# A change to a kernel

A Trainium2 kernel in Tile for eight cores. Each change is traced through the code before it is run; then its result is given, and at the end why.

## The inputs

From the reference program:

~~~python
D_MODEL = 1024
BATCH = 1
SEQ = 1024
DEPTH = 1
GRID_W = 64
CTX_LEN = 256
N_MIXERS = 2
M_HEADS = 4
M_DV = D_MODEL // M_HEADS
M_DK = M_DV // 2
M_CHUNK = 128
M_PROJ = 2 * M_HEADS * M_DK + 2 * M_HEADS * M_DV + 4 * M_HEADS
F_GROUPS = 8
F_GROUP_DIM = D_MODEL // F_GROUPS
FFN_DIM = 2816
CONV_W = 3
EPS = 1e-6
kernel_name = "hybrid_mlstm_fourier_dit_block"
_drawn_inputs = setup_float32
def setup_float32(seed: int = 0) -> dict:
    key = jax.random.key(0)
    ks = jax.random.split(key, 24)
    D, F = D_MODEL, FFN_DIM
    NA = (DEPTH + N_MIXERS - 1) // N_MIXERS
    NB = DEPTH // N_MIXERS
    nrm = jax.random.normal
    x = nrm(ks[0], (BATCH, SEQ, D), jnp.float32)
    c = nrm(ks[1], (BATCH, D), jnp.float32)
    ctx = nrm(ks[2], (BATCH, CTX_LEN, D), jnp.float32)
    c_ctx = nrm(ks[3], (D,), jnp.float32)
    ada_w = nrm(ks[4], (DEPTH, D, 6 * D), jnp.float32) * D ** -0.5
    ada_b = 0.02 * nrm(ks[5], (DEPTH, 6 * D), jnp.float32)
    pre_mix_g = 1.0 + 0.05 * nrm(ks[6], (DEPTH, D), jnp.float32)
    post_mix_g = 1.0 + 0.05 * nrm(ks[7], (DEPTH, D), jnp.float32)
    pre_ffn_g = 1.0 + 0.05 * nrm(ks[8], (DEPTH, D), jnp.float32)
    post_ffn_g = 1.0 + 0.05 * nrm(ks[9], (DEPTH, D), jnp.float32)
    ffn_up_w = nrm(ks[10], (DEPTH, D, 2 * F), jnp.float32) * D ** -0.5
    ffn_conv_w = nrm(ks[11], (DEPTH, CONV_W, F), jnp.float32) * CONV_W ** -0.5
    ffn_conv_b = 0.02 * nrm(ks[12], (DEPTH, F), jnp.float32)
    ffn_down_w = nrm(ks[13], (DEPTH, F, D), jnp.float32) * F ** -0.5
    m_in_w = nrm(ks[14], (NA, D, M_PROJ), jnp.float32) * D ** -0.5
    lin_b = 0.02 * nrm(ks[15], (NA, M_PROJ - 4 * M_HEADS), jnp.float32)
    f_base = jnp.linspace(3.0, 6.0, M_HEADS, dtype=jnp.float32)
    gn = 0.1 * nrm(ks[16], (NA, 4, M_HEADS), jnp.float32)
    gate_b = gn + jnp.stack([jnp.zeros_like(f_base), f_base, jnp.zeros_like(f_base), f_base])[None]
    m_in_b = jnp.concatenate([lin_b, gate_b.reshape(NA, 4 * M_HEADS)], axis=-1)
    m_norm_g = 1.0 + 0.05 * nrm(ks[17], (NA, M_HEADS * M_DV), jnp.float32)
    m_out_w = nrm(ks[18], (NA, M_HEADS * M_DV, D), jnp.float32) * (M_HEADS * M_DV) ** -0.5
    f_out_w = nrm(ks[19], (NB, D, D), jnp.float32) * D ** -0.5
    f_out_b = 0.02 * nrm(ks[20], (NB, D), jnp.float32)
    return {"x": x, "c": c, "ctx": ctx, "c_ctx": c_ctx,
            "ada_w": ada_w, "ada_b": ada_b,
            "pre_mix_g": pre_mix_g, "post_mix_g": post_mix_g,
            "pre_ffn_g": pre_ffn_g, "post_ffn_g": post_ffn_g,
            "ffn_up_w": ffn_up_w, "ffn_conv_w": ffn_conv_w, "ffn_conv_b": ffn_conv_b,
            "ffn_down_w": ffn_down_w,
            "m_in_w": m_in_w, "m_in_b": m_in_b, "m_norm_g": m_norm_g, "m_out_w": m_out_w,
            "f_out_w": f_out_w, "f_out_b": f_out_b}
def setup_float32(seed=0):
    import zlib
    import numpy as np
    out = dict(_drawn_inputs(seed))
    spreads = {}
    factors = {'ffn_conv_b': 7.751}
    for name, (base, spread) in spreads.items():
        noise = np.random.default_rng([zlib.crc32(name.encode()), seed]).standard_normal(out[name].shape)
        drawn = base * np.exp(spread * noise) if base else spread * noise
        out[name] = __import__('jax').numpy.asarray(drawn.astype(out[name].dtype))
    for name, factor in factors.items():
        out[name] = (out[name] * factor).astype(out[name].dtype)
    return out
def setup_inputs():
    return {k: jnp.asarray(v).astype(jnp.bfloat16) for k, v in setup_float32(0).items()}
~~~

## The kernel

This version passes the check below. Parts that the changes do not touch are left out, as marked.

~~~python
import concourse.bass as bass
from concourse import libnrt, mybir
AX = ("core_a", "core_b", "hbm")
BF = mybir.dt.bfloat16
F32 = mybir.dt.float32
ACT = mybir.ActivationFunctionType
ALU = mybir.AluOpType
AXX = mybir.AxisListType.X
EPS = 1e-6
NEG = -1e30
def input_shard_spec():
    return {
        "c": (None, AX),
        "c_ctx": (AX,),
        "ada_w": (None, AX, None),
    }
def kernel(tc, ins, outs):
    nc = tc.nc
    out = outs[0]
    V, S, G, T = nc.vector, nc.scalar, nc.gpsimd, nc.tensor
    ds = bass.ds
    pid = nc.partition_id()
    hd = pid // 2
    par = pid % 2
    partner = hd * 2 + par * (-1) + 1
# ... lines 26 to 29 left out
    ) as psp, tc.psum_pool(name="pacc", bufs=1) as pacc:
        def ps(shape, dtype=F32):
            return psp.tile(shape, dtype, name="ps", tag="ps")
        def st(shape, dtype, name, tag=None):
            return sb.tile(shape, dtype, name=name, tag=tag or name)
        S.preload_act_table_set("natural_log_exp_and_others")
        adaw = st([128, 6144], BF, "adaw")
        nc.sync.dma_start(out=adaw[:, 0:2048], in_=ins["ada_w"][0, :, 0:2048])
        c2 = st([128, 2], BF, "c2")
        S.dma_start(out=c2[:, 0:1], in_=ins["c"][0].unsqueeze(1))
        S.dma_start(out=c2[:, 1:2], in_=ins["c_ctx"][:].unsqueeze(1))
        xx = [st([128, 2, 2, 1024], BF, f"xx{n}", tag=f"w{n}") for n in range(3)]
        xt = [xx[i // 2][:, 0, i % 2] for i in range(6)]
        xs = [xx[i // 2][:, 1, i % 2] for i in range(6)]
        for i in range(4):
            nc.sync.dma_start(
# ... lines 46 to 51 left out
        vr2 = st([88, 128], BF, "vr2")
        def rows(ap):
            return ap.rearrange("(a b) -> a b", b=128)
        S.dma_start(out=vr[0:48, :], in_=rows(ins["ada_b"][0]))
        S.dma_start(out=vr[48:56, :], in_=rows(ins["pre_mix_g"][0]))
        idf = st([128, 128], F32, "idf")
        G.memset(idf[:], 1.0)
        G.affine_select(out=idf[:], in_=idf[:], compare_op=ALU.is_equal, fill=0.0, base=0, pattern=[[-1, 128]], channel_multiplier=1)
        idb = st([128, 128], BF, "idb")
# ... lines 61 to 65 left out
        onesb = st([1, 128], BF, "onesb")
# ... lines 67 to 71 left out
        brow = st([1, 516], BF, "brow")
        b16 = st([1, 16], BF, "b16")
        G.dma_start(out=b16[:], in_=b_in[0:1, 3072:3088])
        G.dma_start(out=brow[:, 0:256], in_=b_in[0:1, ds(hd * 256 + 1024, 256)])
        G.dma_start(out=brow[:, 260:516], in_=b_in[0:1, ds(hd * 256 + 2048, 256)])
        G.dma_start(out=vr[82:83, :], in_=b_in[0:1, ds(hd * 128, 128)])
        G.dma_start(out=vr[83:84, :], in_=b_in[0:1, ds(hd * 128 + 512, 128)])
        for row, name in [(56, "pre_ffn_g"), (64, "post_mix_g"), (72, "post_ffn_g")]:
            S.dma_start(out=vr[row : row + 8, :], in_=rows(ins[name][0]))
        S.dma_start(out=vr[80:82, :], in_=rows(ins["m_norm_g"][0, ds(hd * 256, 256)]))
# ... lines 82 to 85 left out
        msk = st([128, 2, 128], BF, "msk")
        def rsq(o, i, scale):
            G.tensor_scalar(out=o, in0=i, scalar1=scale, scalar2=EPS, op0=ALU.mult, op1=ALU.add)
            G.tensor_tensor(o, o, mhalf[:, 0 : o.shape[1]], op=ALU.pow)
        w3 = w_in[0].rearrange("(k p) n -> p k n", p=128)
        gw16 = st([128, 8, 16], BF, "gw16")
        wkk = st([128, 8, 128], BF, "wkk")
        wq = st([128, 8, 128], BF, "wq")
        wv = st([128, 8, 260], BF, "wv")
        wo = st([128, 8, 256], BF, "wo")
        wout = [st([128, 4, 1024], BF, f"wout{i}", tag=f"w{9 + i}") for i in range(2)]
        xr = st([128, 1024], BF, "xr")
        u3 = ins["ffn_up_w"][0].rearrange("(k p) n -> p k n", p=128)
        d3 = ins["ffn_down_w"][0].rearrange("(f p) n -> p f n", p=128)
        pieces = []
        for g in range(6):
            pieces += [("u", 2 * g)] + ([("u", 2 * g + 1)] if g < 5 else [])
            if g > 0:
                pieces.append(("d", g - 1))
        pieces.append(("d", 5))
        slots = [f"w{i}" for i in (0, 1, 2, 3, 4, 5, 6, 7, 8, 9, 10, 0, 1, 2, 3, 4, 5)]
        fw = {}
        def load(n, gate=None):
            kind, q = pieces[n]
            t = st([128, 4096], BF, f"fw{n}", tag=slots[n])
            if gate is not None:
                V.tensor_copy(t[0:1, 0:1], gate)
                V.tensor_copy(t[0:1, 2048:2049], gate)
            if kind == "u":
                v = t[:].rearrange("p (a k n) -> p a k n", a=2, k=8)
                for a in range(2):
                    nc.sync.dma_start(out=v[:, a], in_=u3[:, :, a * 2816 + q * 256 : a * 2816 + q * 256 + 256])
            else:
                v = t[:].rearrange("p (f n) -> p f n", n=1024)
                for h in range(2 if q < 5 else 1):
                    nc.sync.dma_start(out=v[:, 2 * h : 2 * h + 2], in_=d3[:, 4 * q + 2 * h : 4 * q + 2 * h + 2, :])
            fw[(kind, q)] = v
        adas = st([128, 96], F32, "adas")
        adr1 = st([128, 8, 32], F32, "adr1")
        adr2 = st([128, 8, 64], F32, "adr2")
        mx = st([128, 2], F32, "mx")
        mall = st([128, 8, 2], F32, "mall")
        stx = st([128, 258], BF, "stx")
        stall = st([128, 8, 258], BF, "stall")
        yT = st([128, 2, 512], BF, "yT")
# ... lines 131 to 137 left out
        ) as cc:
            sems = list(cc.sems)
            def bcast(o, i, **kw):
                s = sems.pop(0)
                inc = cc.remote_dma_broadcast_einops(o, i, remote_sem=s, **kw)
                cc.wait_inc(s, inc, acquire=[o])
# ... lines 144 to 148 left out
            V.tensor_tensor(csil[:], c2[:], ce[:], op=ALU.mult)
            pa = ps([128, 32])
            for ct in range(16):
                T.matmul(pa[:, 2 * ct : 2 * ct + 2], lhsT=adaw[:, ct * 128 : (ct + 1) * 128], rhs=csil[:], start=True, stop=True)
            V.tensor_copy(adas[:, 0:32], pa[:, 0:32])
            bcast(adr1[:], adas[:, 0:32], repeat="R p f -> S p R f")
            V.tensor_copy(gw16[0:1, 0, 0:1], adas[0:1, 0:1])
            nc.sync.dma_start(out=gw16[:], in_=w3[:, :, 3072:3088])
            nc.sync.dma_start(out=wv[:, :, 0:256], in_=w3[:, :, ds(hd * 256 + 1024, 256)])
            nc.sync.dma_start(out=wq[:], in_=w3[:, :, ds(hd * 128, 128)])
            nc.sync.dma_start(out=wkk[:], in_=w3[:, :, ds(hd * 128 + 512, 128)])
            nc.sync.dma_start(out=adaw[:, 2048:6144], in_=ins["ada_w"][0, :, 2048:6144])
            nc.sync.dma_start(out=wo[:], in_=w3[:, :, ds(hd * 256 + 2048, 256)])
            G.dma_start(out=vr2[0:66, :], in_=ins["ffn_conv_w"][0].rearrange("j (a b) -> (j a) b", b=128))
            G.dma_start(out=vr2[66:88, :], in_=rows(ins["ffn_conv_b"][0]))
            wo3 = ins["m_out_w"][0].rearrange("(k p) n -> p k n", p=128)
            for i in range(2):
                nc.sync.dma_start(out=wout[i][:], in_=wo3[:, 4 * i : 4 * i + 4, :])
            nc.sync.dma_start(out=xr[0:64, :], in_=x[0, ds(pid * 64, 64), :])
            nc.sync.dma_start(out=xr[64:128, :], in_=x[0, ds(hd * (-128) + par * 64 + 896, 64), :])
            for n in range(3):
                load(n)
            pv = ps([128, 128], BF)
            T.transpose(pv[:], vr[:], idb[:])
            vt = st([128, 128], F32, "vt")
            V.tensor_copy(vt[:], pv[:])
            b16v = b16[:].rearrange("p (g h) -> p g h", h=4)
            V.tensor_copy(brow[:, 256:258].unsqueeze(2), b16v[:, ds(par * 2, 2), ds(hd, 1)])
            V.tensor_copy(brow[:, 258:260].unsqueeze(2), b16v[:, ds(par * (-2) + 2, 2), ds(hd, 1)])
            ss = st([128, 6], F32, "ss")
            rs = st([128, 6], F32, "rs")
            junk = st([128, 1024], BF, "junk")
            junk2 = st([128, 1024], BF, "junk2")
            order = [2, 3, 4, 5, 0, 1]
            for n, i in enumerate(order):
                if n % 2 == 0:
                    S.activation(junk[:], xt[i], ACT.Square, accum_out=ss[:, i : i + 1])
                else:
                    V.scalar_tensor_tensor(junk2[:], in0=xt[i], scalar=1.0, in1=xt[i], op0=ALU.mult, op1=ALU.mult, accum_out=ss[:, i : i + 1])
                    lo = order[n - 1]
                    rsq(rs[:, lo : lo + 2], ss[:, lo : lo + 2], 1.0 / 1024)
            for i in order:
                V.tensor_scalar_mul(xs[i], xt[i], rs[:, i : i + 1])
            ptx = [ps([128, 2, 512], BF) for _ in range(4)]
            for i in range(4):
                for k in range(8):
                    T.transpose(ptx[k // 2][:, k % 2, i * 128 : (i + 1) * 128], xs[2 + i][:, k * 128 : (k + 1) * 128], idb[:])
            ptc = [pacc.tile([128, 4, 256], BF, name="ptc", tag=f"acc{i}") for i in range(2)]
            for i in range(2):
                for k in range(8):
                    T.transpose(ptc[k // 4][:, k % 4, i * 128 : (i + 1) * 128], xs[i][:, k * 128 : (k + 1) * 128], idb[:])
            pb = [ps([128, 260]), ps([128, 256])]
            T.matmul(pb[0][:], lhsT=onesb[:], rhs=brow[:, 0:260], start=True, stop=True)
            T.matmul(pb[1][:], lhsT=onesb[:], rhs=brow[:, 260:516], start=True, stop=True)
            bb = st([128, 516], F32, "bb")
            S.copy(bb[:, 0:260], pb[0][:])
            S.copy(bb[:, 260:516], pb[1][:])
            mod = st([128, 48, 2], F32, "mod")
            V.tensor_reduce(out=mod[:, 0:16, :].rearrange("p a b -> p (a b)"), in_=adr1[:].rearrange("p r f -> p f r"), axis=AXX, op=ALU.add)
            B1 = st([128, 8, 2], F32, "B1")
            A1 = st([128, 8, 2], F32, "A1")
# ... lines 210 to 213 left out
            hxT = st([128, 8, 768], BF, "hxT")
            def affine(o, i, a, b, act):
                if act:
                    S.activation(o, i, ACT.Identity, scale=a, bias=b)
                else:
                    V.tensor_scalar(out=o, in0=i, scalar1=a, scalar2=b, op0=ALU.mult, op1=ALU.add)
            kk = (0, 2, 1, 3, 4, 6, 5, 7)
            for k in kk:
                affine(hxT[:, k, 256:768], ptx[k // 2][:, k % 2, :], A1[:, k, 0:1], B1[:, k, 0:1], k // 2 % 2)
# ... lines 223 to 230 left out
            V.memset(vv[:, :, 256:257], 1.0)
            def vmm(p, i, k):
                T.matmul(p[:], lhsT=hxT[:, k, i * 128 : (i + 1) * 128], rhs=wv[:, k, :], start=(k == 0), stop=(k == 7))
            def vevac(p, i):
                V.tensor_tensor(lz[:, :, i], p[:, 256:258], bb[:, 256:258], op=ALU.add)
                if i >= 2:
                    V.tensor_tensor(lz[:, :, 11 - i], p[:, 258:260], bb[:, 258:260], op=ALU.add)
                V.tensor_tensor(vv[:, i, 0:256], p[:, 0:256], bb[:, 0:256], op=ALU.add)
# ... lines 239 to 254 left out
            def oproj(j):
                p = ps([128, 256])
                for k in range(8):
                    T.matmul(p[:], lhsT=hxT[:, k, 256 + j * 128 : 384 + j * 128], rhs=wo[:, k, :], start=(k == 0), stop=(k == 7))
                V.tensor_tensor(sg[:, j, :], p[:], bb[:, 260:516], op=ALU.add)
                S.activation(sg[:, j, :], sg[:, j, :], ACT.Tanh, scale=0.5)
            lf = st([128, 10], F32, "lf")
            V.scalar_tensor_tensor(lf[:], in0=z, scalar=-1.0, in1=z, op0=ALU.mult, op1=ALU.max)
            S.activation(lf[:], lf[:], ACT.Exp, scale=-1.0)
            ln = S.activation(lf[:], lf[:], ACT.Ln, bias=1.0)
# ... lines 265 to 297 left out
            dm = st([128, 8], F32, "dm")
            def diag(d):
                pd = ps([128, 4, 128])
                for j in range(4):
                    col = 2 + j if d == 0 else 6 + j
                    T.matmul(pd[:, j, :], lhsT=ab[:, col : col + 1].to_broadcast([128, 128]), rhs=idb[:], start=True, stop=False)
                    T.matmul(pd[:, j, :], lhsT=idb[:], rhs=msk[:, 1 - d, :], start=False, stop=True)
                V.tensor_reduce(out=dm[:, 4 * d : 4 * d + 4], in_=pd[:], axis=AXX, op=ALU.max)
# ... lines 306 to 322 left out
            M = st([128, 8], F32, "M")
# ... lines 324 to 334 left out
            pgc = st([128, 2, 8], BF, "pgc")
            pgb = st([128, 2, 1024], BF, "pgb")
            vt2 = st([128, 88], F32, "vt2")
            ng = st([128, 2], F32, "ng")
            pa2 = ps([128, 64])
            for ct in range(32):
                T.matmul(pa2[:, 2 * ct : 2 * ct + 2], lhsT=adaw[:, (16 + ct) * 128 : (17 + ct) * 128], rhs=csil[:], start=True, stop=True)
            S.copy(adas[:, 32:96], pa2[:])
            bcast(adr2[:], adas[:, 32:96], repeat="R p f -> S p R f")
            def ada_cols():
                V.tensor_reduce(out=mod[:, 16:48, :].rearrange("p a b -> p (a b)"), in_=adr2[:].rearrange("p r f -> p f r"), axis=AXX, op=ALU.add)
                V.tensor_tensor(mv[:], mod[:, 16:48, 0], vt[:, 16:48], op=ALU.add)
                V.scalar_tensor_tensor(A2[:], in0=mv[:, 16:24], scalar=1.0, in1=vt[:, 56:64], op0=ALU.add, op1=ALU.mult)
                V.tensor_tensor(pgc[:, 0, :], mv[:, 0:8], vt[:, 64:72], op=ALU.mult)
                V.tensor_tensor(pgc[:, 1, :], mv[:, 24:32], vt[:, 72:80], op=ALU.mult)
                V.tensor_scalar_mul(ng[:], vt[:, 80:82], 0.5)
            def ada_rows():
                for a in range(2):
                    for hf in range(2):
                        p = ps([128, 4, 128])
                        for k in range(4):
                            kx = hf * 4 + k
                            T.matmul(p[:, k, :], lhsT=pgc[:, a, kx : kx + 1].to_broadcast([128, 128]), rhs=idb[:], start=True, stop=True)
                        S.copy(pgb[:, a, hf * 512 : (hf + 1) * 512], p[:].rearrange("p a b -> p (a b)"))
                p = ps([128, 88], BF)
                T.transpose(p[:], vr2[:], idb[0:88, 0:88])
                S.copy(vt2[:], p[:])
            pkk = ps([128, 6, 128], BF)
            for i in range(6):
                T.transpose(pkk[:, i, :], kT[:, i * 128 : (i + 1) * 128], idb[:])
            oproj(0)
            kw = st([128, 6, 128], BF, "kw")
            for i in range(6):
                if i % 2:
                    S.activation(kw[:, i, :], pkk[:, i, :], ACT.Copy, scale=ws[:, i : i + 1])
                else:
                    V.tensor_scalar_mul(kw[:, i, :], pkk[:, i, :], ws[:, i : i + 1])
            oproj(1)
            pc = ps([128, 257])
            for i in range(6):
                T.matmul(pc[:], lhsT=kw[:, i, :], rhs=vv[:, i, :], start=(i == 0), stop=(i == 5))
            V.tensor_copy(stx[:, 0:257], pc[:])
            G.memset(stx[:, 257:258], 0.0)
            bcast(stall[:], stx[:], repeat="R p f -> S p R f")
            for n in range(3, 7):
                load(n, stx[0:1, 0:1])
            Pall = st([128, 10, 512], BF, "Pall", tag="adaw")
            Pn = [Pall[:, i] for i in range(6)]
            Pf = [Pall[:, 6 + i] for i in range(4)]
            def brow_mm(p, j, col, d, masked):
                T.matmul(p[:, j * 128 : (j + 1) * 128], lhsT=Mb[:, col : col + 1].to_broadcast([128, 128]), rhs=nidb[:], start=True, stop=not masked)
                if masked:
                    T.matmul(p[:, j * 128 : (j + 1) * 128], lhsT=idb[:], rhs=msk[:, d, :], start=False, stop=True)
            def score(i):
                pS = ps([128, 512])
                T.matmul(pS[:], lhsT=kT[:, i * 128 : (i + 1) * 128], rhs=qT[:], start=True, stop=True)
                return pS
            def near(i, pS, p):
                lo = max(0, i - 2) * 128
                E = wk.tile([128, 512], F32, name="E", tag="E")
                S.activation(E[:, lo:], p[:, lo:], ACT.Exp, bias=a10[:, i : i + 1])
                V.tensor_tensor(Pn[i][:, lo:], pS[:, lo:], E[:, lo:], op=ALU.mult)
            pbc = ps([128, 512])
            for j in range(4):
                brow_mm(pbc, j, j, 0, False)
            near(0, score(0), pbc)
            near(1, score(1), pbc)
            min_ = st([128, 2], F32, "min_")
            V.tensor_copy(min_[:], mall[:, ds(partner, 1), :].squeeze(1))
            V.tensor_scalar(out=Mb[:, 4:8], in0=M[:, 4:8], scalar1=min_[:, 0:1], scalar2=None, op0=ALU.max)
            mt = st([128, 8], F32, "mt")
            fl = st([128, 8], F32, "fl")
            for o in range(4):
# ... lines 408 to 416 left out
                E = wk.tile([128, 512], F32, name="E", tag="E")
                S.activation(E[:, :hi], p[:, :hi], ACT.Exp, bias=a10[:, 9 - o : 10 - o])
                V.tensor_tensor(Pf[o][:, :hi], pS[:, :hi], E[:, :hi], op=ALU.mult)
                if o == 1:
                    V.tensor_tensor(mt[:], Gs[:, 2:10], Mb[:], op=ALU.add)
                    S.activation(fl[:], mt[:], ACT.Exp, scale=-1.0)
            oproj(2)
            p = ps([128, 512])
            for j in range(4):
                brow_mm(p, j, 7 - j, 1, False)
            E = wk.tile([128, 512], F32, name="E", tag="E")
            S.activation(E[:], p[:], ACT.Exp, bias=min_[:, 0:1])
            qb = st([128, 512], BF, "qb")
            V.tensor_tensor(qb[:], qT[:], E[:], op=ALU.mult)
            oproj(3)
            t1 = st([128, 4, 256], F32, "t1", tag="hxT")
            hs = st([128, 4, 256], F32, "hs", tag="wv")
            hg = st([128, 4, 256], BF, "hg", tag="wo")
            hj = st([128, 256], BF, "hj")
# ... lines 436 to 438 left out
            yb = st([128, 4, 256], BF, "yb")
            Cin = st([128, 258], BF, "Cin")
            pns = []
            for j in range(4):
                p = ps([128, 257])
                for i in range(3 + j):
                    T.matmul(p[:], lhsT=Pn[i][:, j * 128 : (j + 1) * 128], rhs=vv[:, i, :], start=(i == 0), stop=(i == 2 + j))
# ... lines 446 to 449 left out
            V.reciprocal(rn[:, 0:4], rn[:, 0:4])
            for j in range(4):
                S.activation(t1[:, j, :], pns[j][:, 0:256], ACT.Copy, scale=rn[:, j : j + 1])
            ada_cols()
            V.tensor_copy(Cin[:], stall[:, ds(partner, 1), :].squeeze(1))
            pfs = [pacc.tile([128, 257], F32, name="pf", tag=f"acc{i}") for i in range(2)] + [ps([128, 257]) for _ in range(2)]
            js = (3, 2, 1, 0)
            for n, j in enumerate(js):
# ... lines 458 to 462 left out
            for b in range(2):
# ... lines 464 to 470 left out
                for n in (2 * b, 2 * b + 1):
                    j = js[n]
                    V.scalar_tensor_tensor(hs[:, n, :], in0=pfs[n][:, 0:256], scalar=rn[:, 4 + n : 5 + n], in1=t1[:, j, :], op0=ALU.mult, op1=ALU.add)
                    sqi = S.activation(hj[:], hs[:, n, :], ACT.Square, accum_out=hss[:, n : n + 1])
                rsq(hr[:, 2 * b : 2 * b + 2], hss[:, 2 * b : 2 * b + 2], 1.0 / 256)
            with tc.issue_after(sqi.ins):
                S.preload_act_table_set("silu_and_others")
            for n, j in enumerate(js):
                V.scalar_tensor_tensor(hg[:, n, :], in0=sg[:, j, :], scalar=1.0, in1=hs[:, n, :], op0=ALU.add, op1=ALU.mult)
            ada_rows()
            def warm(n, rhs):
                p = ps([128, 512])
                for _ in range(n):
                    T.matmul(p[:], lhsT=idb[:], rhs=rhs, start=True, stop=True)
            warm(6, qb[:])
            py = [ps([128, 512], BF) for _ in range(2)]
            for n, j in enumerate(js):
                if n % 2:
                    S.activation(yb[:, j, :], hg[:, n, :], ACT.Copy, scale=hr[:, n : n + 1])
                else:
                    V.tensor_scalar_mul(yb[:, j, :], hg[:, n, :], hr[:, n : n + 1])
                for ct in range(2):
                    T.transpose(py[ct][:, j * 128 : (j + 1) * 128], yb[:, j, ct * 128 : (ct + 1) * 128], idb[:])
            V.tensor_scalar_mul(yT[:, 0, :], py[0][:], ng[:, 0:1])
            S.activation(yT[:, 1, :], py[1][:], ACT.Copy, scale=ng[:, 1:2])
            bcast(yall[:], yT[:], rearrange="R p c (S t) -> S p c R t")
            for n in range(7, 9):
                load(n, yT[0:1, 0, 0:1])
            warm(8, yT[:, 0, :])
            u = st([128, 1024], F32, "u", tag="hxT")
            x1 = st([128, 1024], F32, "x1", tag="sg")
            sq = st([128, 2], F32, "sq")
            for hf in range(2):
                sl = slice(hf * 512, (hf + 1) * 512)
                p = ps([128, 512])
                n = 0
                for hh in range(4):
                    for ct in range(2):
                        T.matmul(p[:], lhsT=yall[:, ct, 2 * hh : 2 * hh + 2, :].rearrange("p r t -> p (r t)"), rhs=wout[hh // 2][:, (2 * hh + ct) % 4, sl], start=(n == 0), stop=(n == 7))
                        n += 1
                S.activation(junk[:, sl], p[:], ACT.Square, accum_out=sq[:, hf : hf + 1])
                V.tensor_tensor(u[:, sl], p[:], pgb[:, 0, sl], op=ALU.mult)
            for n in range(9, 17):
                load(n)
            warm(16, junk[:, 512:1024])
            r1 = st([128, 1], F32, "r1")
            V.tensor_tensor(r1[:], sq[:, 0:1], sq[:, 1:2], op=ALU.add)
            rsq(r1[:], r1[:], 1.0 / 1024)
            sq2 = st([128, 2], F32, "sq2")
            for hf in range(2):
                sl = slice(hf * 512, (hf + 1) * 512)
                V.scalar_tensor_tensor(x1[:, sl], in0=u[:, sl], scalar=r1[:], in1=xr[:, sl], op0=ALU.mult, op1=ALU.add)
                S.activation(junk[:, sl], x1[:, sl], ACT.Square, accum_out=sq2[:, hf : hf + 1])
            r2 = st([128, 1], F32, "r2")
            V.tensor_tensor(r2[:], sq2[:, 0:1], sq2[:, 1:2], op=ALU.add)
            rsq(r2[:], r2[:], 1.0 / 1024)
            xn = st([128, 1024], BF, "xn", tag="junk2")
            hx2T = st([128, 8, 128], BF, "hx2T")
            for hf in range(2):
                sl = slice(hf * 512, (hf + 1) * 512)
# ... lines 531 to 536 left out
                    T.transpose(ph[:, k, :], xn[:, (4 * hf + k) * 128 : (4 * hf + k + 1) * 128], idb[:])
                for k in range(4):
                    kx = 4 * hf + k
                    affine(hx2T[:, kx, :], ph[:, k, :], A2[:, kx : kx + 1], mv[:, 8 + kx : 9 + kx], hf)
            actT = st([128, 22, 128], BF, "actT")
            acc = [pacc.tile([128, 512], F32, name="acc", tag=f"acc{i}") for i in range(2)]
            def up(g):
                nf_ = 4 if g < 5 else 2
                pg_ = ps([128, 4, 2, 64])
                pu = ps([128, 4, 128])
                for f in range(nf_):
                    w = fw[("u", (4 * g + f) // 2)]
                    fs = slice((f % 2) * 128, (f % 2) * 128 + 128)
                    for a, o in ((1, pg_[:, f].rearrange("p r t -> p (r t)")), (0, pu[:, f])):
                        for k in range(8):
                            T.matmul(o, lhsT=w[:, a, k, fs], rhs=hx2T[:, k, :], start=(k == 0), stop=(k == 7))
                tg = wk.tile([128, 4, 2, 64], F32, name="tg", tag="E")
                for f in range(nf_):
                    ft = 4 * g + f
                    S.activation(tg[:, f], pg_[:, f], ACT.Identity, scale=vt2[:, 22 + ft : 23 + ft], bias=vt2[:, 66 + ft : 67 + ft])
                for f in range(nf_):
                    ft = 4 * g + f
                    V.scalar_tensor_tensor(tg[:, f, :, 1:64], in0=pg_[:, f, :, 0:63], scalar=vt2[:, ft : ft + 1], in1=tg[:, f, :, 1:64], op0=ALU.mult, op1=ALU.add)
                    V.scalar_tensor_tensor(tg[:, f, :, 0:63], in0=pg_[:, f, :, 1:64], scalar=vt2[:, 44 + ft : 45 + ft], in1=tg[:, f, :, 0:63], op0=ALU.mult, op1=ALU.add)
                sv = wk.tile([128, 4, 128], F32, name="sv", tag="E")
                S.activation(sv[:, 0:nf_], tg[:, 0:nf_].rearrange("p f r t -> p f (r t)"), ACT.Silu)
                V.tensor_tensor(actT[:, 4 * g : 4 * g + nf_, :], sv[:, 0:nf_], pu[:, 0:nf_], op=ALU.mult)
            def down(g):
                for f in range(4 if g < 5 else 2):
                    ft = 4 * g + f
                    for hf in range(2):
                        T.matmul(acc[hf][:], lhsT=actT[:, ft, :], rhs=fw[("d", g)][:, f, hf * 512 : (hf + 1) * 512], start=(ft == 0), stop=(ft == 21))
            up(0)
            for g in range(1, 6):
                up(g)
                down(g - 1)
            down(5)
            sq3 = st([128, 2], F32, "sq3")
            r3 = st([128, 1], F32, "r3")
# ... lines 576 to 611 left out
~~~

## The check

Each version is built for the chip and then run in the instruction-level simulator with its race detector on. The run must end, and the outputs must be finite and agree with the reference within bounds. A version can fail by a data race, a semaphore race, a deadlock, NaN or inf, wrong values, a read of memory that it has not written, or a refusal by the build. The simulator fills memory that was never written with NaN and refuses most reads of bytes that still belong to an earlier tile. Tile gives a tile its slot at its first write; tiles of one tag take their slots in the order in which the code first writes them, while other ready work may be reordered; a deadlock over slots is found when the kernel is built.

## Change 1, to the kernel above

~~~diff
--- before.py
+++ after.py
@@ -33,11 +33,15 @@
         def st(shape, dtype, name, tag=None):
             return sb.tile(shape, dtype, name=name, tag=tag or name)
         S.preload_act_table_set("natural_log_exp_and_others")
+        sync_dep = mybir.DependencyInfo(mybir.DependencyClass.Sync, mybir.DependencyReason.DATA)
+        def after(ins_, first):
+            tc.add_manual_dep(ins_.ins, first.ins.name, sync_dep, reason="hold")
+            return ins_
+        c2 = st([128, 2], BF, "c2")
+        nc.sync.dma_start(out=c2[:, 0:1], in_=ins["c"][0].unsqueeze(1))
+        nc.sync.dma_start(out=c2[:, 1:2], in_=ins["c_ctx"][:].unsqueeze(1))
         adaw = st([128, 6144], BF, "adaw")
         nc.sync.dma_start(out=adaw[:, 0:2048], in_=ins["ada_w"][0, :, 0:2048])
-        c2 = st([128, 2], BF, "c2")
-        S.dma_start(out=c2[:, 0:1], in_=ins["c"][0].unsqueeze(1))
-        S.dma_start(out=c2[:, 1:2], in_=ins["c_ctx"][:].unsqueeze(1))
         xx = [st([128, 2, 2, 1024], BF, f"xx{n}", tag=f"w{n}") for n in range(3)]
         xt = [xx[i // 2][:, 0, i % 2] for i in range(6)]
         xs = [xx[i // 2][:, 1, i % 2] for i in range(6)]
@@ -87,6 +91,11 @@
         def rsq(o, i, scale):
             G.tensor_scalar(out=o, in0=i, scalar1=scale, scalar2=EPS, op0=ALU.mult, op1=ALU.add)
             G.tensor_tensor(o, o, mhalf[:, 0 : o.shape[1]], op=ALU.pow)
+        epsc = st([128, 1], F32, "epsc")
+        V.memset(epsc[:], EPS)
+        def rsa(o, i, scale):
+            S.activation(o, i, ACT.Ln, scale=scale, bias=epsc[:])
+            return S.activation(o, o, ACT.Exp, scale=-0.5)
         w3 = w_in[0].rearrange("(k p) n -> p k n", p=128)
         gw16 = st([128, 8, 16], BF, "gw16")
         wkk = st([128, 8, 128], BF, "wkk")
@@ -97,28 +106,27 @@
         xr = st([128, 1024], BF, "xr")
         u3 = ins["ffn_up_w"][0].rearrange("(k p) n -> p k n", p=128)
         d3 = ins["ffn_down_w"][0].rearrange("(f p) n -> p f n", p=128)
-        pieces = []
-        for g in range(6):
-            pieces += [("u", 2 * g)] + ([("u", 2 * g + 1)] if g < 5 else [])
-            if g > 0:
-                pieces.append(("d", g - 1))
-        pieces.append(("d", 5))
+        pieces = [("u", q) for q in range(6)] + [("d", 0)]
+        for g in (3, 4):
+            pieces += [("u", 2 * g), ("u", 2 * g + 1), ("d", g - 2)]
+        pieces += [("u", 10), ("d", 3), ("d", 4), ("d", 5)]
         slots = [f"w{i}" for i in (0, 1, 2, 3, 4, 5, 6, 7, 8, 9, 10, 0, 1, 2, 3, 4, 5)]
         fw = {}
         def load(n, gate=None):
             kind, q = pieces[n]
             t = st([128, 4096], BF, f"fw{n}", tag=slots[n])
-            if gate is not None:
-                V.tensor_copy(t[0:1, 0:1], gate)
-                V.tensor_copy(t[0:1, 2048:2049], gate)
             if kind == "u":
                 v = t[:].rearrange("p (a k n) -> p a k n", a=2, k=8)
-                for a in range(2):
-                    nc.sync.dma_start(out=v[:, a], in_=u3[:, :, a * 2816 + q * 256 : a * 2816 + q * 256 + 256])
+                d = [nc.sync.dma_start(out=v[:, a], in_=u3[:, :, a * 2816 + q * 256 : a * 2816 + q * 256 + 256]) for a in range(2)]
             else:
                 v = t[:].rearrange("p (f n) -> p f n", n=1024)
-                for h in range(2 if q < 5 else 1):
+                d = [
                     nc.sync.dma_start(out=v[:, 2 * h : 2 * h + 2], in_=d3[:, 4 * q + 2 * h : 4 * q + 2 * h + 2, :])
+                    for h in range(2 if q < 5 else 1)
+                ]
+            if gate is not None:
+                for i in d:
+                    after(i, gate)
             fw[(kind, q)] = v
         adas = st([128, 96], F32, "adas")
         adr1 = st([128, 8, 32], F32, "adr1")
@@ -150,24 +158,25 @@
             pa = ps([128, 32])
             for ct in range(16):
                 T.matmul(pa[:, 2 * ct : 2 * ct + 2], lhsT=adaw[:, ct * 128 : (ct + 1) * 128], rhs=csil[:], start=True, stop=True)
-            V.tensor_copy(adas[:, 0:32], pa[:, 0:32])
+            ad1 = V.tensor_copy(adas[:, 0:32], pa[:, 0:32])
             bcast(adr1[:], adas[:, 0:32], repeat="R p f -> S p R f")
-            V.tensor_copy(gw16[0:1, 0, 0:1], adas[0:1, 0:1])
-            nc.sync.dma_start(out=gw16[:], in_=w3[:, :, 3072:3088])
-            nc.sync.dma_start(out=wv[:, :, 0:256], in_=w3[:, :, ds(hd * 256 + 1024, 256)])
-            nc.sync.dma_start(out=wq[:], in_=w3[:, :, ds(hd * 128, 128)])
-            nc.sync.dma_start(out=wkk[:], in_=w3[:, :, ds(hd * 128 + 512, 128)])
-            nc.sync.dma_start(out=adaw[:, 2048:6144], in_=ins["ada_w"][0, :, 2048:6144])
-            nc.sync.dma_start(out=wo[:], in_=w3[:, :, ds(hd * 256 + 2048, 256)])
-            G.dma_start(out=vr2[0:66, :], in_=ins["ffn_conv_w"][0].rearrange("j (a b) -> (j a) b", b=128))
-            G.dma_start(out=vr2[66:88, :], in_=rows(ins["ffn_conv_b"][0]))
+            def held(**kw):
+                after(nc.sync.dma_start(**kw), ad1)
+            held(out=gw16[:], in_=w3[:, :, 3072:3088])
+            held(out=wv[:, :, 0:256], in_=w3[:, :, ds(hd * 256 + 1024, 256)])
+            held(out=wq[:], in_=w3[:, :, ds(hd * 128, 128)])
+            held(out=wkk[:], in_=w3[:, :, ds(hd * 128 + 512, 128)])
+            held(out=wo[:], in_=w3[:, :, ds(hd * 256 + 2048, 256)])
+            held(out=adaw[:, 2048:6144], in_=ins["ada_w"][0, :, 2048:6144])
+            held(out=vr2[0:66, :], in_=ins["ffn_conv_w"][0].rearrange("j (a b) -> (j a) b", b=128))
+            held(out=vr2[66:88, :], in_=rows(ins["ffn_conv_b"][0]))
             wo3 = ins["m_out_w"][0].rearrange("(k p) n -> p k n", p=128)
             for i in range(2):
-                nc.sync.dma_start(out=wout[i][:], in_=wo3[:, 4 * i : 4 * i + 4, :])
-            nc.sync.dma_start(out=xr[0:64, :], in_=x[0, ds(pid * 64, 64), :])
-            nc.sync.dma_start(out=xr[64:128, :], in_=x[0, ds(hd * (-128) + par * 64 + 896, 64), :])
+                held(out=wout[i][:], in_=wo3[:, 4 * i : 4 * i + 4, :])
+            held(out=xr[0:64, :], in_=x[0, ds(pid * 64, 64), :])
+            held(out=xr[64:128, :], in_=x[0, ds(hd * (-128) + par * 64 + 896, 64), :])
             for n in range(3):
-                load(n)
+                load(n, ad1)
             pv = ps([128, 128], BF)
             T.transpose(pv[:], vr[:], idb[:])
             vt = st([128, 128], F32, "vt")
@@ -175,6 +184,12 @@
             b16v = b16[:].rearrange("p (g h) -> p g h", h=4)
             V.tensor_copy(brow[:, 256:258].unsqueeze(2), b16v[:, ds(par * 2, 2), ds(hd, 1)])
             V.tensor_copy(brow[:, 258:260].unsqueeze(2), b16v[:, ds(par * (-2) + 2, 2), ds(hd, 1)])
+            pb = [ps([128, 260]), ps([128, 256])]
+            T.matmul(pb[0][:], lhsT=onesb[:], rhs=brow[:, 0:260], start=True, stop=True)
+            T.matmul(pb[1][:], lhsT=onesb[:], rhs=brow[:, 260:516], start=True, stop=True)
+            bb = st([128, 516], F32, "bb")
+            S.copy(bb[:, 0:260], pb[0][:])
+            S.copy(bb[:, 260:516], pb[1][:])
             ss = st([128, 6], F32, "ss")
             rs = st([128, 6], F32, "rs")
             junk = st([128, 1024], BF, "junk")
@@ -186,9 +201,12 @@
                 else:
                     V.scalar_tensor_tensor(junk2[:], in0=xt[i], scalar=1.0, in1=xt[i], op0=ALU.mult, op1=ALU.mult, accum_out=ss[:, i : i + 1])
                     lo = order[n - 1]
-                    rsq(rs[:, lo : lo + 2], ss[:, lo : lo + 2], 1.0 / 1024)
-            for i in order:
-                V.tensor_scalar_mul(xs[i], xt[i], rs[:, i : i + 1])
+                    rsa(rs[:, lo : lo + 2], ss[:, lo : lo + 2], 1.0 / 1024)
+                    for q in (lo, lo + 1):
+                        if lo == 0:
+                            S.activation(xs[q], xt[q], ACT.Copy, scale=rs[:, q : q + 1])
+                        else:
+                            V.tensor_scalar_mul(xs[q], xt[q], rs[:, q : q + 1])
             ptx = [ps([128, 2, 512], BF) for _ in range(4)]
             for i in range(4):
                 for k in range(8):
@@ -197,12 +215,6 @@
             for i in range(2):
                 for k in range(8):
                     T.transpose(ptc[k // 4][:, k % 4, i * 128 : (i + 1) * 128], xs[i][:, k * 128 : (k + 1) * 128], idb[:])
-            pb = [ps([128, 260]), ps([128, 256])]
-            T.matmul(pb[0][:], lhsT=onesb[:], rhs=brow[:, 0:260], start=True, stop=True)
-            T.matmul(pb[1][:], lhsT=onesb[:], rhs=brow[:, 260:516], start=True, stop=True)
-            bb = st([128, 516], F32, "bb")
-            S.copy(bb[:, 0:260], pb[0][:])
-            S.copy(bb[:, 260:516], pb[1][:])
             mod = st([128, 48, 2], F32, "mod")
             V.tensor_reduce(out=mod[:, 0:16, :].rearrange("p a b -> p (a b)"), in_=adr1[:].rearrange("p r f -> p f r"), axis=AXX, op=ALU.add)
             B1 = st([128, 8, 2], F32, "B1")
@@ -214,9 +226,9 @@
             hxT = st([128, 8, 768], BF, "hxT")
             def affine(o, i, a, b, act):
                 if act:
-                    S.activation(o, i, ACT.Identity, scale=a, bias=b)
+                    return S.activation(o, i, ACT.Identity, scale=a, bias=b)
                 else:
-                    V.tensor_scalar(out=o, in0=i, scalar1=a, scalar2=b, op0=ALU.mult, op1=ALU.add)
+                    return V.tensor_scalar(out=o, in0=i, scalar1=a, scalar2=b, op0=ALU.mult, op1=ALU.add)
             kk = (0, 2, 1, 3, 4, 6, 5, 7)
             for k in kk:
                 affine(hxT[:, k, 256:768], ptx[k // 2][:, k % 2, :], A1[:, k, 0:1], B1[:, k, 0:1], k // 2 % 2)
@@ -257,7 +269,7 @@
                 for k in range(8):
                     T.matmul(p[:], lhsT=hxT[:, k, 256 + j * 128 : 384 + j * 128], rhs=wo[:, k, :], start=(k == 0), stop=(k == 7))
                 V.tensor_tensor(sg[:, j, :], p[:], bb[:, 260:516], op=ALU.add)
-                S.activation(sg[:, j, :], sg[:, j, :], ACT.Tanh, scale=0.5)
+                return S.activation(sg[:, j, :], sg[:, j, :], ACT.Tanh, scale=0.5)
             lf = st([128, 10], F32, "lf")
             V.scalar_tensor_tensor(lf[:], in0=z, scalar=-1.0, in1=z, op0=ALU.mult, op1=ALU.max)
             S.activation(lf[:], lf[:], ACT.Exp, scale=-1.0)
@@ -336,11 +348,6 @@
             pgb = st([128, 2, 1024], BF, "pgb")
             vt2 = st([128, 88], F32, "vt2")
             ng = st([128, 2], F32, "ng")
-            pa2 = ps([128, 64])
-            for ct in range(32):
-                T.matmul(pa2[:, 2 * ct : 2 * ct + 2], lhsT=adaw[:, (16 + ct) * 128 : (17 + ct) * 128], rhs=csil[:], start=True, stop=True)
-            S.copy(adas[:, 32:96], pa2[:])
-            bcast(adr2[:], adas[:, 32:96], repeat="R p f -> S p R f")
             def ada_cols():
                 V.tensor_reduce(out=mod[:, 16:48, :].rearrange("p a b -> p (a b)"), in_=adr2[:].rearrange("p r f -> p f r"), axis=AXX, op=ALU.add)
                 V.tensor_tensor(mv[:], mod[:, 16:48, 0], vt[:, 16:48], op=ALU.add)
@@ -359,25 +366,6 @@
                 p = ps([128, 88], BF)
                 T.transpose(p[:], vr2[:], idb[0:88, 0:88])
                 S.copy(vt2[:], p[:])
-            pkk = ps([128, 6, 128], BF)
-            for i in range(6):
-                T.transpose(pkk[:, i, :], kT[:, i * 128 : (i + 1) * 128], idb[:])
-            oproj(0)
-            kw = st([128, 6, 128], BF, "kw")
-            for i in range(6):
-                if i % 2:
-                    S.activation(kw[:, i, :], pkk[:, i, :], ACT.Copy, scale=ws[:, i : i + 1])
-                else:
-                    V.tensor_scalar_mul(kw[:, i, :], pkk[:, i, :], ws[:, i : i + 1])
-            oproj(1)
-            pc = ps([128, 257])
-            for i in range(6):
-                T.matmul(pc[:], lhsT=kw[:, i, :], rhs=vv[:, i, :], start=(i == 0), stop=(i == 5))
-            V.tensor_copy(stx[:, 0:257], pc[:])
-            G.memset(stx[:, 257:258], 0.0)
-            bcast(stall[:], stx[:], repeat="R p f -> S p R f")
-            for n in range(3, 7):
-                load(n, stx[0:1, 0:1])
             Pall = st([128, 10, 512], BF, "Pall", tag="adaw")
             Pn = [Pall[:, i] for i in range(6)]
             Pf = [Pall[:, 6 + i] for i in range(4)]
@@ -399,6 +387,29 @@
                 brow_mm(pbc, j, j, 0, False)
             near(0, score(0), pbc)
             near(1, score(1), pbc)
+            pkk = ps([128, 6, 128], BF)
+            for i in range(6):
+                T.transpose(pkk[:, i, :], kT[:, i * 128 : (i + 1) * 128], idb[:])
+            kw = st([128, 6, 128], BF, "kw")
+            for i in range(6):
+                if i % 2:
+                    S.activation(kw[:, i, :], pkk[:, i, :], ACT.Copy, scale=ws[:, i : i + 1])
+                else:
+                    V.tensor_scalar_mul(kw[:, i, :], pkk[:, i, :], ws[:, i : i + 1])
+            pa2 = ps([128, 64])
+            for ct in range(32):
+                T.matmul(pa2[:, 2 * ct : 2 * ct + 2], lhsT=adaw[:, (16 + ct) * 128 : (17 + ct) * 128], rhs=csil[:], start=True, stop=True)
+            S.copy(adas[:, 32:96], pa2[:])
+            bcast(adr2[:], adas[:, 32:96], repeat="R p f -> S p R f")
+            oproj(0)
+            pc = ps([128, 257])
+            for i in range(6):
+                T.matmul(pc[:], lhsT=kw[:, i, :], rhs=vv[:, i, :], start=(i == 0), stop=(i == 5))
+            sx = V.tensor_copy(stx[:, 0:257], pc[:])
+            G.memset(stx[:, 257:258], 0.0)
+            bcast(stall[:], stx[:], repeat="R p f -> S p R f")
+            for n in range(3, 7):
+                load(n, sx)
             min_ = st([128, 2], F32, "min_")
             V.tensor_copy(min_[:], mall[:, ds(partner, 1), :].squeeze(1))
             V.tensor_scalar(out=Mb[:, 4:8], in0=M[:, 4:8], scalar1=min_[:, 0:1], scalar2=None, op0=ALU.max)
@@ -417,10 +428,11 @@
                 E = wk.tile([128, 512], F32, name="E", tag="E")
                 S.activation(E[:, :hi], p[:, :hi], ACT.Exp, bias=a10[:, 9 - o : 10 - o])
                 V.tensor_tensor(Pf[o][:, :hi], pS[:, :hi], E[:, :hi], op=ALU.mult)
+                if o in (1, 2):
+                    oproj(o)
                 if o == 1:
                     V.tensor_tensor(mt[:], Gs[:, 2:10], Mb[:], op=ALU.add)
                     S.activation(fl[:], mt[:], ACT.Exp, scale=-1.0)
-            oproj(2)
             p = ps([128, 512])
             for j in range(4):
                 brow_mm(p, j, 7 - j, 1, False)
@@ -428,7 +440,9 @@
             S.activation(E[:], p[:], ACT.Exp, bias=min_[:, 0:1])
             qb = st([128, 512], BF, "qb")
             V.tensor_tensor(qb[:], qT[:], E[:], op=ALU.mult)
-            oproj(3)
+            th = oproj(3)
+            with tc.issue_after(th.ins):
+                S.preload_act_table_set("natural_log_exp_and_others")
             t1 = st([128, 4, 256], F32, "t1", tag="hxT")
             hs = st([128, 4, 256], F32, "hs", tag="wv")
             hg = st([128, 4, 256], BF, "hg", tag="wo")
@@ -439,6 +453,7 @@
             yb = st([128, 4, 256], BF, "yb")
             Cin = st([128, 258], BF, "Cin")
             pns = []
+            V.tensor_copy(Cin[:], stall[:, ds(partner, 1), :].squeeze(1))
             for j in range(4):
                 p = ps([128, 257])
                 for i in range(3 + j):
@@ -450,8 +465,6 @@
             V.reciprocal(rn[:, 0:4], rn[:, 0:4])
             for j in range(4):
                 S.activation(t1[:, j, :], pns[j][:, 0:256], ACT.Copy, scale=rn[:, j : j + 1])
-            ada_cols()
-            V.tensor_copy(Cin[:], stall[:, ds(partner, 1), :].squeeze(1))
             pfs = [pacc.tile([128, 257], F32, name="pf", tag=f"acc{i}") for i in range(2)] + [ps([128, 257]) for _ in range(2)]
             js = (3, 2, 1, 0)
             for n, j in enumerate(js):
@@ -472,12 +485,9 @@
                     j = js[n]
                     V.scalar_tensor_tensor(hs[:, n, :], in0=pfs[n][:, 0:256], scalar=rn[:, 4 + n : 5 + n], in1=t1[:, j, :], op0=ALU.mult, op1=ALU.add)
                     sqi = S.activation(hj[:], hs[:, n, :], ACT.Square, accum_out=hss[:, n : n + 1])
-                rsq(hr[:, 2 * b : 2 * b + 2], hss[:, 2 * b : 2 * b + 2], 1.0 / 256)
-            with tc.issue_after(sqi.ins):
-                S.preload_act_table_set("silu_and_others")
+                rsa(hr[:, 2 * b : 2 * b + 2], hss[:, 2 * b : 2 * b + 2], 1.0 / 256)
             for n, j in enumerate(js):
                 V.scalar_tensor_tensor(hg[:, n, :], in0=sg[:, j, :], scalar=1.0, in1=hs[:, n, :], op0=ALU.add, op1=ALU.mult)
-            ada_rows()
             def warm(n, rhs):
                 p = ps([128, 512])
                 for _ in range(n):
@@ -491,39 +501,48 @@
                     V.tensor_scalar_mul(yb[:, j, :], hg[:, n, :], hr[:, n : n + 1])
                 for ct in range(2):
                     T.transpose(py[ct][:, j * 128 : (j + 1) * 128], yb[:, j, ct * 128 : (ct + 1) * 128], idb[:])
-            V.tensor_scalar_mul(yT[:, 0, :], py[0][:], ng[:, 0:1])
+            yi = V.tensor_scalar_mul(yT[:, 0, :], py[0][:], ng[:, 0:1])
             S.activation(yT[:, 1, :], py[1][:], ACT.Copy, scale=ng[:, 1:2])
             bcast(yall[:], yT[:], rearrange="R p c (S t) -> S p c R t")
             for n in range(7, 9):
-                load(n, yT[0:1, 0, 0:1])
-            warm(8, yT[:, 0, :])
+                load(n, yi)
+            ada_cols()
+            ada_rows()
+            warm(7, yT[:, 0, :])
             u = st([128, 1024], F32, "u", tag="hxT")
             x1 = st([128, 1024], F32, "x1", tag="sg")
-            sq = st([128, 2], F32, "sq")
+            cuts = (slice(0, 512), slice(512, 896), slice(896, 1024))
+            sq = st([128, 4, 3], F32, "sq")
+            V.memset(sq[:], 0.0)
             for hf in range(2):
-                sl = slice(hf * 512, (hf + 1) * 512)
-                p = ps([128, 512])
+                S.activation(junk[:, 0:512], xr[:, hf * 512 : hf * 512 + 512], ACT.Square, accum_out=sq[:, 3, hf : hf + 1])
+            for c, sl in enumerate(cuts):
+                w = sl.stop - sl.start
+                p = ps([128, w])
                 n = 0
                 for hh in range(4):
                     for ct in range(2):
                         T.matmul(p[:], lhsT=yall[:, ct, 2 * hh : 2 * hh + 2, :].rearrange("p r t -> p (r t)"), rhs=wout[hh // 2][:, (2 * hh + ct) % 4, sl], start=(n == 0), stop=(n == 7))
                         n += 1
-                S.activation(junk[:, sl], p[:], ACT.Square, accum_out=sq[:, hf : hf + 1])
+                S.activation(junk[:, sl], p[:], ACT.Square, accum_out=sq[:, 0, c : c + 1])
                 V.tensor_tensor(u[:, sl], p[:], pgb[:, 0, sl], op=ALU.mult)
+                S.activation(junk[:, sl], u[:, sl], ACT.Square, accum_out=sq[:, 1, c : c + 1])
+                V.scalar_tensor_tensor(junk2[:, sl], in0=u[:, sl], scalar=2.0, in1=xr[:, sl], op0=ALU.mult, op1=ALU.mult, accum_out=sq[:, 2, c : c + 1])
             for n in range(9, 17):
                 load(n)
-            warm(16, junk[:, 512:1024])
+            warm(13, yT[:, 1, :])
+            sm = st([128, 4], F32, "sm")
+            V.tensor_reduce(out=sm[:], in_=sq[:], axis=AXX, op=ALU.add)
             r1 = st([128, 1], F32, "r1")
-            V.tensor_tensor(r1[:], sq[:, 0:1], sq[:, 1:2], op=ALU.add)
-            rsq(r1[:], r1[:], 1.0 / 1024)
-            sq2 = st([128, 2], F32, "sq2")
+            rsa(r1[:], sm[:, 0:1], 1.0 / 1024)
+            r2 = st([128, 1], F32, "r2")
+            V.scalar_tensor_tensor(r2[:], in0=sm[:, 1:2], scalar=r1[:], in1=sm[:, 2:3], op0=ALU.mult, op1=ALU.add)
+            V.scalar_tensor_tensor(r2[:], in0=r2[:], scalar=r1[:], in1=sm[:, 3:4], op0=ALU.mult, op1=ALU.add)
+            V.tensor_scalar_max(r2[:], r2[:], 0.0)
+            rsa(r2[:], r2[:], 1.0 / 1024)
             for hf in range(2):
                 sl = slice(hf * 512, (hf + 1) * 512)
                 V.scalar_tensor_tensor(x1[:, sl], in0=u[:, sl], scalar=r1[:], in1=xr[:, sl], op0=ALU.mult, op1=ALU.add)
-                S.activation(junk[:, sl], x1[:, sl], ACT.Square, accum_out=sq2[:, hf : hf + 1])
-            r2 = st([128, 1], F32, "r2")
-            V.tensor_tensor(r2[:], sq2[:, 0:1], sq2[:, 1:2], op=ALU.add)
-            rsq(r2[:], r2[:], 1.0 / 1024)
             xn = st([128, 1024], BF, "xn", tag="junk2")
             hx2T = st([128, 8, 128], BF, "hx2T")
             for hf in range(2):
@@ -537,7 +556,9 @@
                     T.transpose(ph[:, k, :], xn[:, (4 * hf + k) * 128 : (4 * hf + k + 1) * 128], idb[:])
                 for k in range(4):
                     kx = 4 * hf + k
-                    affine(hx2T[:, kx, :], ph[:, k, :], A2[:, kx : kx + 1], mv[:, 8 + kx : 9 + kx], hf)
+                    af = affine(hx2T[:, kx, :], ph[:, k, :], A2[:, kx : kx + 1], mv[:, 8 + kx : 9 + kx], hf)
+            with tc.issue_after(af.ins):
+                S.preload_act_table_set("silu_and_others")
             actT = st([128, 22, 128], BF, "actT")
             acc = [pacc.tile([128, 512], F32, name="acc", tag=f"acc{i}") for i in range(2)]
             def up(g):
@@ -567,9 +588,11 @@
                     for hf in range(2):
                         T.matmul(acc[hf][:], lhsT=actT[:, ft, :], rhs=fw[("d", g)][:, f, hf * 512 : (hf + 1) * 512], start=(ft == 0), stop=(ft == 21))
             up(0)
-            for g in range(1, 6):
+            up(1)
+            for g in range(2, 6):
                 up(g)
-                down(g - 1)
+                down(g - 2)
+            down(4)
             down(5)
             sq3 = st([128, 2], F32, "sq3")
             r3 = st([128, 1], F32, "r3")
~~~

### Trace

1. Hunks in order.
 - `c2` loads move to the sync queue; `after` adds manual Sync edges.
 - `epsc` and `rsa` (Ln then Exp on ScalarE) are added.
 - `pieces` is reordered; `load` is gated by edges, not by writes into the tile.
 - `ad1` and `held` gate the weight loads; `vr2` moves to the sync queue.
 - `pb`/`bb` move up; `rsa` and the `xs` scaling enter the loop over `order`.
 - `affine` and `oproj` return instructions.
 - `pa2`, `pkk`, `kw`, `pc` and their broadcasts move below `near(0)` and `near(1)`, so `adaw` is read after `Pall` (tag `adaw`) is written in code order.
 - `oproj(1)`, `oproj(2)` enter the `o` loop; table preloads move; the `Cin` copy moves up.
 - `ada_cols()` and `ada_rows()` move below the `yall` broadcast.
 - `sq` becomes [128, 4, 3]; `r2` is computed algebraically.
 - Up/down now run with a lag of two.

2. Manual edges. `tc.add_manual_dep(ins_.ins, first.ins.name, sync_dep, ...)` gives the DMA first and the gate's name second. Is a load lost without the former marker write? No: `after(i, gate)` adds only order, while the DMA still writes the whole region it wrote before. The marker elements lay inside those regions.

3. Norm of x. `order = [2, 3, 4, 5, 0, 1]`. At n = 1, `lo = 2`, `ss[:, 2:4]` has both columns, and `xs[2]`, `xs[3]` are written. At n = 3 it is 4 and 5. At n = 5 `lo = 0`, and ScalarE writes `xs[0]` and `xs[1]`. Exp(-0.5 * Ln(ss/1024 + EPS)) is the same rsqrt. `epsc` is filled by `V.memset(epsc[:], EPS)` before the first Ln, and a [128, 1] bias pointer is legal.

4. Pieces. The list is u0 to u5, d0, then u6, u7, d1, u8, u9, d2, u10, d3, d4, d5: 7 + 6 + 4 = 17, matching `slots`. Load 11 (u9) takes w0 from u0, free after `up(0)`; load 13 (u10) takes w2 from u2, free after `up(1)`; load 16 (d5) takes w5 from u5, free after `up(2)`. The consumers are `up(4)`, `up(5)` and `down(5)`, all later. Loads 9 and 10 take the slots of `wout`, read by the output projection before them. For g = 2 to 5 the loop runs `down(0)` to `down(3)`, then 4 and 5; ft goes 0 to 21 in order, so start and stop stay right.

5. `Pall` against `adaw`. `near(0)` writes `Pn[0][:, lo:]` before `T.matmul(pa2[...], lhsT=adaw[...])` in code order. Does this lock? The slot of `Pall` is granted at its first write, after the release of `adaw`, which hangs on all its readers, `pa2` included. Does `pa2` need `near(0)`? Its operands are `adaw` and `csil`; its PSUM slot is the fifth of the run `pbc`, score 0, score 1, `pkk`, `pa2`. None of the first four needs `pa2` for its first write. Two banks go to `acc0` and `acc1`, leaving at most six for `ps`; the pool's count is in lines left out. With five or more, the `pa2` matmuls run while the multiply in `near(0)` is held. With four, `pa2` would wait for a score tile that waits for `pa2`. The printed lines do not settle it, so this is a possible fault only.

6. `stx`, `stall`, `Cin`. `sx` writes columns 0 to 256 and the memset column 257; the broadcast fills `stall`. The moved `V.tensor_copy(Cin[:], stall[...])` still comes after that broadcast and its wait with `acquire=[o]`. That place closes.

7. Moving `ada_cols()`: which names does it write? `mod[:, 16:48]`, `mv`, `A2`, both columns of `pgc`, and, by its last line, `V.tensor_scalar_mul(ng[:], vt[:, 80:82], 0.5)`, `ng`. The readers of each follow.
 - `pgc` is read in `ada_rows`, called right after: written in time.
 - `pgb` is read in `V.tensor_tensor(u[:, sl], p[:], pgb[:, 0, sl], ...)`, after `ada_rows()`: written in time.
 - `mv` and `A2` are read by the second `affine`, later still.
 - `ng` is read in `yi = V.tensor_scalar_mul(yT[:, 0, :], py[0][:], ng[:, 0:1])` and in `S.activation(yT[:, 1, :], py[1][:], ACT.Copy, scale=ng[:, 1:2])`. Both now stand before `ada_cols()`.

8. Can anything else supply `ng`? `ng = st([128, 2], F32, "ng")` only declares it, with its own tag. The sole printed writer is the line inside `ada_cols`, whose body the diff leaves as it was. The function is called once, formerly just after the `t1` activations and so before `yT`. Could the scheduler lift the write above the reads? Dependencies follow the traced order, so a write traced after two reads of the same bytes is ordered behind them. It cannot serve them. The reads of `ng` on VectorE and ScalarE therefore meet bytes that were never written, on every schedule. A filler of NaN there would pass into `yT`, then by the broadcast into `yall` on the cores.

9. Remaining places. `sq` is zeroed first, which covers `sq[:, 3, 2]`. The sum of (r1*u + xr)^2 is r1*(r1*sm1 + sm2) + sm3, with the factor 2 in `scalar=2.0`; the code computes this. The cuts 512, 384 and 128 each fit one bank, keeping the skill's limit of 512 fp32 columns per matmul output. `xn` takes the tag of `junk2`, whose last write now precedes it. `warm(13, yT[:, 1, :])` reads written bytes.

10. Weighing. The possible slot lock in step 5 hangs on an unseen pool count and looks avoidable with six banks. The read of `ng` before its only write is certain from the printed lines. The forecast is a failure by a read of memory never written, at the scaling that makes `yT`; NaN would be the consequence rather than the first sign.

Verdict before the run: it reads memory that it has not written, or goes out of bounds (chance of passing: 4 in 100).

### Result

The version read memory that it had not written, or went out of bounds.

~~~text
concourse.bass_interp.WorkerFailure: Worker process crashed during simulation: 1 (exit code 1), 2 (exit code 1), 5 (exit code 1), 7 (exit code 1), 8 (exit code 1)
Worker 1 raised RuntimeError: Attempt to read data for sbuf tensor ng_539 (id: 85) accessed memory that's uninitialized
(The other workers' errors are in this exception's `raised`, and on stderr.)
~~~

## Trying a fix

Steps 7 and 8 found this fault. Worker 1's message names `ng_539` (id 85), the tile `ng`, as uninitialized. The repair needs its write traced before `yT`; beside its declaration, where `vt` is already written, `ada_cols()` can keep its new place.

~~~diff
--- before.py
+++ after.py
@@ -349,4 +349,5 @@
             vt2 = st([128, 88], F32, "vt2")
             ng = st([128, 2], F32, "ng")
+            V.tensor_scalar_mul(ng[:], vt[:, 80:82], 0.5)
             def ada_cols():
                 V.tensor_reduce(out=mod[:, 16:48, :].rearrange("p a b -> p (a b)"), in_=adr2[:].rearrange("p r f -> p f r"), axis=AXX, op=ALU.add)
@@ -355,5 +356,4 @@
                 V.tensor_tensor(pgc[:, 0, :], mv[:, 0:8], vt[:, 64:72], op=ALU.mult)
                 V.tensor_tensor(pgc[:, 1, :], mv[:, 24:32], vt[:, 72:80], op=ALU.mult)
-                V.tensor_scalar_mul(ng[:], vt[:, 80:82], 0.5)
             def ada_rows():
                 for a in range(2):
~~~

Both columns of `ng` are now written before the two scalings that make `yT`, from columns 80 and 81 of `vt`. No tile, bank or semaphore is added. The build reached simulation, which speaks against the slot lock of step 5. The remaining risk is a second fault behind the first, in the later norms, the reordered loads or the left-out tail; the printed lines show none, so a pass is likely. Chance of passing: 88 in 100.

The patched version passed the check.

The patched version passed; it was not run on a chip. The patch cures the fault: `ng` is written from `vt` before `yT` reads it. It gives up nothing that the change set out to do, and `ada_cols()` and `ada_rows()` stay below the `yall` broadcast. The pass also shows that the slot lock weighed in step 5 does not occur here. No other hunk was tested alone.

## Why change 1 failed

Tile derives order from the traced accesses: a write traced after a read of the same bytes is ordered behind that read and cannot feed it. The rule comes from the code's order and the stated check on unwritten memory. Before the change, `ada_cols()` was called after the `t1` activations and ahead of `yT`, and that protected the two scalings.

A chip's output would be harmed too: `yT` would be scaled by whatever bytes lay in that slot, and the broadcast would pass the result on (not run).

The trace in hindsight. The forecast before the first run was right. Steps 7 and 8 decided it: they list every name that `ada_cols` writes, find both readers of `ng` ahead of the call, and rule out a rescue by the scheduler.

Steps 3 and 4 hold: at n = 1 `ss[:, 2:4]` has both columns, and the piece count 7 + 6 + 4 = 17 and the tile reuse recount correctly.

One sentence of step 5 is false: with four slots `pa2` need not wait for a score tile, because `pkk` is read only to make `kw`, which needs neither `adaw` nor `Pall`, so its slot can come free.

Step 5 rested on left-out lines, the pool's count of `ps` buffers. The patched version keeps the order of `near(0)`, `near(1)`, `pkk` and `pa2`, and it built and passed: the doubted slot lock does not occur.

To carry over. When a call to a helper that writes several tiles is moved later, list every tile it writes and find the first reader of each; one small scale left in the helper can lose its write before its read.
